# Opening of the kernel: order of the first weight and x loads, the split of the first two panels, the four forget-gate products and their PSUM tiles

A Trainium2 kernel in Tile, reviewed for correctness before it was run.

## The reference

~~~python
import math
import jax, jax.numpy as jnp
from jax import lax
import numpy as np
D_MODEL = 1024
BATCH = 1
SEQ = 512
DEPTH = 1
CHUNK = 64
Q_BLOCK = 128
N_MEM = 256
MIX_WIDTH = D_MODEL
FOX_WIDTH = MIX_WIDTH // 2
HGRN_WIDTH = MIX_WIDTH - FOX_WIDTH
FOX_HEAD_DIM = 64
FOX_HEADS = FOX_WIDTH // FOX_HEAD_DIM
HGRN_KEY_DIM = 128
HGRN_HEADS = HGRN_WIDTH // HGRN_KEY_DIM
HGRN_VAL_DIM = HGRN_WIDTH // HGRN_HEADS
X_HEADS = 4
X_HEAD_DIM = D_MODEL // X_HEADS
D_FF = 4 * D_MODEL
EPS = 1e-6
SPLITS = (FOX_WIDTH, FOX_WIDTH, FOX_WIDTH, FOX_HEADS, HGRN_WIDTH, HGRN_WIDTH, HGRN_WIDTH, HGRN_WIDTH)
IN_COLS = sum(SPLITS)
kernel_name = "hymba_fox_hgrn2_memory_block"
def rmsnorm(x, g):
    xf = x.astype(jnp.float32)
    y = xf * lax.rsqrt(jnp.mean(xf * xf, axis=-1, keepdims=True) + EPS)
    return (y * g.astype(jnp.float32)).astype(x.dtype)
def fox_attention(q, k, v, log_f):
    b_, h_, s_, d_ = q.shape
    nb = s_ // Q_BLOCK
    scale = 1.0 / math.sqrt(d_)
    F = jnp.cumsum(log_f, axis=-1)
    qb = q.reshape(b_, h_, nb, Q_BLOCK, d_).transpose(2, 0, 1, 3, 4)
    Fb = F.reshape(b_, h_, nb, Q_BLOCK).transpose(2, 0, 1, 3)
    pos = jnp.arange(s_, dtype=jnp.int32).reshape(nb, Q_BLOCK)
    key_pos = jnp.arange(s_, dtype=jnp.int32)
    def block(args):
        qi, Fi, pi = args
        s = jnp.einsum('bhqd,bhkd->bhqk', qi, k).astype(jnp.float32) * scale
        s = s + Fi[..., None] - F[:, :, None, :]
        mask = pi[:, None] >= key_pos[None, :]
        s = jnp.where(mask, s, -jnp.inf)
        p = jax.nn.softmax(s, axis=-1)
        return jnp.einsum('bhqk,bhkd->bhqd', p.astype(v.dtype), v)
    out = lax.map(block, (qb, Fb, pos))
    return out.transpose(1, 2, 0, 3, 4).reshape(b_, h_, s_, d_)
def hgrn2_chunkwise(q, f_logit, i, lb):
    b_, s_, _ = q.shape
    n_c = s_ // CHUNK
    def heads(t, d):
        return t.astype(jnp.float32).reshape(b_, n_c, CHUNK, HGRN_HEADS, d).transpose(1, 0, 3, 2, 4)
    lbh = lb.astype(jnp.float32).reshape(HGRN_HEADS, 1, HGRN_KEY_DIM)
    f = lbh + (1.0 - lbh) * jax.nn.sigmoid(heads(f_logit, HGRN_KEY_DIM))
    kk = 1.0 - f
    g = jnp.log(f)
    qq = jax.nn.silu(heads(q, HGRN_KEY_DIM))
    ii = heads(i, HGRN_VAL_DIM)
    causal = jnp.tril(jnp.ones((CHUNK, CHUNK), dtype=bool))
    def step(state, inp):
        qc, kc, ic, gc = inp
        bcum = jnp.cumsum(gc, axis=2)
        diff = bcum[:, :, :, None, :] - bcum[:, :, None, :, :]
        decay = jnp.exp(jnp.where(causal[:, :, None], diff, -jnp.inf))
        attn = jnp.einsum('bhtd,bhsd,bhtsd->bhts', qc, kc, decay)
        intra = jnp.einsum('bhts,bhsv->bhtv', attn, ic)
        inter = jnp.einsum('bhtd,bhdv->bhtv', qc * jnp.exp(bcum), state)
        b_last = bcum[:, :, -1]
        k_dec = kc * jnp.exp(b_last[:, :, None, :] - bcum)
        new_state = jnp.exp(b_last)[..., None] * state + jnp.einsum('bhsd,bhsv->bhdv', k_dec, ic)
        return new_state, intra + inter
    s0 = jnp.zeros((b_, HGRN_HEADS, HGRN_KEY_DIM, HGRN_VAL_DIM), jnp.float32)
    _, outs = lax.scan(step, s0, (qq, kk, ii, g))
    return outs.transpose(1, 0, 3, 2, 4).reshape(b_, s_, HGRN_HEADS, HGRN_VAL_DIM)
def memory_cross_attention(h, mem_n, w_q, w_kv, w_o):
    b_, s_, _ = h.shape
    m_ = mem_n.shape[1]
    q = (h @ w_q).reshape(b_, s_, X_HEADS, X_HEAD_DIM)
    kv = mem_n @ w_kv
    k, v = jnp.split(kv, 2, axis=-1)
    k = k.reshape(b_, m_, X_HEADS, X_HEAD_DIM)
    v = v.reshape(b_, m_, X_HEADS, X_HEAD_DIM)
    s = jnp.einsum('bshd,bmhd->bhsm', q, k).astype(jnp.float32) / math.sqrt(X_HEAD_DIM)
    p = jax.nn.softmax(s, axis=-1)
    o = jnp.einsum('bhsm,bmhd->bshd', p.astype(v.dtype), v).reshape(b_, s_, D_MODEL)
    return o @ w_o
def setup_inputs(seed: int = 0) -> dict:
    key = jax.random.key(seed)
    ks = jax.random.split(key, 20)
    nrm = lambda k, shape, s: jax.random.normal(k, shape, jnp.float32) * s
    gain = lambda k, shape: 1.0 + 0.02 * jax.random.normal(k, shape, jnp.float32)
    return {
        "x": nrm(ks[0], (BATCH, SEQ, D_MODEL), 1.0),
        "mem": nrm(ks[1], (BATCH, N_MEM, D_MODEL), 1.0),
        "norm_mix_g": gain(ks[2], (DEPTH, D_MODEL)),
        "w_in": nrm(ks[3], (DEPTH, D_MODEL, IN_COLS), D_MODEL ** -0.5),
        "fox_f_bias": 1.0 + 0.1 * jax.random.normal(ks[4], (DEPTH, FOX_HEADS), jnp.float32),
        "hgrn_lb_logits": nrm(ks[5], (DEPTH + 1, HGRN_WIDTH), 0.1),
        "hgrn_norm_g": gain(ks[6], (DEPTH, HGRN_VAL_DIM)),
        "w_out": nrm(ks[7], (DEPTH, MIX_WIDTH, D_MODEL), MIX_WIDTH ** -0.5),
        "norm_x_g": gain(ks[8], (DEPTH, D_MODEL)),
        "norm_mem_g": gain(ks[9], (DEPTH, D_MODEL)),
        "w_xq": nrm(ks[10], (DEPTH, D_MODEL, D_MODEL), D_MODEL ** -0.5),
        "w_xkv": nrm(ks[11], (DEPTH, D_MODEL, 2 * D_MODEL), D_MODEL ** -0.5),
        "w_xo": nrm(ks[12], (DEPTH, D_MODEL, D_MODEL), D_MODEL ** -0.5),
        "norm_ff_g": gain(ks[13], (DEPTH, D_MODEL)),
        "w1": nrm(ks[14], (DEPTH, D_MODEL, D_FF), D_MODEL ** -0.5),
        "w2": nrm(ks[15], (DEPTH, D_FF, D_MODEL), D_FF ** -0.5),
        "final_norm_g": gain(ks[16], (D_MODEL,)),
    }
def reference(x, mem, norm_mix_g, w_in, fox_f_bias, hgrn_lb_logits, hgrn_norm_g, w_out,
              norm_x_g, norm_mem_g, w_xq, w_xkv, w_xo, norm_ff_g, w1, w2, final_norm_g):
    b_, s_, _ = x.shape
    lbs = jnp.cumsum(jax.nn.softmax(hgrn_lb_logits.astype(jnp.float32), axis=0), axis=0)
    split_idx = list(np.cumsum(SPLITS)[:-1])
    h = x
    for l in range(DEPTH):
        hn = rmsnorm(h, norm_mix_g[l])
        proj = hn @ w_in[l]
        fq, fk, fv, ff, gq, gf, gi, gg = jnp.split(proj, split_idx, axis=-1)
        to_heads = lambda t: t.reshape(b_, s_, FOX_HEADS, FOX_HEAD_DIM).transpose(0, 2, 1, 3)
        log_f = jax.nn.log_sigmoid((ff + fox_f_bias[l]).astype(jnp.float32)).transpose(0, 2, 1)
        fox_out = fox_attention(to_heads(fq), to_heads(fk), to_heads(fv), log_f)
        fox_out = fox_out.transpose(0, 2, 1, 3).reshape(b_, s_, FOX_WIDTH)
        rec = hgrn2_chunkwise(gq, gf, gi, lbs[l])
        rec = rmsnorm(rec, hgrn_norm_g[l]) * jax.nn.silu(
            gg.astype(jnp.float32).reshape(b_, s_, HGRN_HEADS, HGRN_VAL_DIM))
        rec = rec.reshape(b_, s_, HGRN_WIDTH).astype(h.dtype)
        h = h + jnp.concatenate([fox_out, rec], axis=-1) @ w_out[l]
        mem_n = rmsnorm(mem, norm_mem_g[l])
        h = h + memory_cross_attention(rmsnorm(h, norm_x_g[l]), mem_n, w_xq[l], w_xkv[l], w_xo[l])
        u = rmsnorm(h, norm_ff_g[l]) @ w1[l]
        h = h + jnp.square(jax.nn.relu(u)) @ w2[l]
    return rmsnorm(h, final_norm_g)
_drawn_inputs = setup_inputs
def setup_inputs(seed=0):
    import zlib
    import numpy as np
    out = dict(_drawn_inputs(seed))
    spreads = {}
    factors = {'norm_mix_g': 3.644,
     'fox_f_bias': 2.781,
     'hgrn_lb_logits': 8.0,
     'hgrn_norm_g': 6.769,
     'norm_x_g': 8.0,
     'norm_mem_g': 8.0,
     'norm_ff_g': 11.574,
     'final_norm_g': 8.212}
    for name, (base, spread) in spreads.items():
        noise = np.random.default_rng([zlib.crc32(name.encode()), seed]).standard_normal(out[name].shape)
        drawn = base * np.exp(spread * noise) if base else spread * noise
        out[name] = __import__('jax').numpy.asarray(drawn.astype(out[name].dtype))
    for name, factor in factors.items():
        out[name] = (out[name] * factor).astype(out[name].dtype)
    return out
~~~

## The kernel before

This version passed the check below.

Parts that the change does not touch are left out, as marked.

~~~python
from collections import deque
from contextlib import ExitStack, nullcontext
import concourse.bass as bass
import concourse.tile as tile
from concourse import mybir
from concourse._compat import with_exitstack
from concourse.masks import make_identity
F32 = mybir.dt.float32
R = mybir.dt.float32r
U8 = mybir.dt.uint8
AF = mybir.ActivationFunctionType
ALU = mybir.AluOpType
AX = mybir.AxisListType
P = 128
S = 512
NT = S // P
D = 1024
KC = D // P
M = 256
WT = 256
FH = 8
FD = 64
DFF = 4096
HG = 512
EPS = 1e-6
ZL, ZN = 1, 2
H1, H2, B0 = 1.0, 1.6, 3.0
GF = 5
WARM = 6
# ... lines 30 to 34 left out
NEG = -3.0e38
# ... lines 36 to 57 left out
):
# ... lines 59 to 63 left out
    s3p = ctx.enter_context(tc.tile_pool(name="s3p", bufs=3))
    wrp = ctx.enter_context(tc.tile_pool(name="wrp", bufs=2))
    whp = ctx.enter_context(tc.tile_pool(name="whp", bufs=4))
    wlp = ctx.enter_context(tc.tile_pool(name="wlp", bufs=4))
    ap_ = ctx.enter_context(tc.tile_pool(name="ap", bufs=3))
    a4p = ctx.enter_context(tc.tile_pool(name="a4p", bufs=4))
    s4p = ctx.enter_context(tc.tile_pool(name="s4p", bufs=12))
    k4p = ctx.enter_context(tc.tile_pool(name="k4p", bufs=4))
    q2p = ctx.enter_context(tc.tile_pool(name="q2p", bufs=2))
    t3p = ctx.enter_context(tc.tile_pool(name="t3p", bufs=2))
    t2p = ctx.enter_context(tc.tile_pool(name="t2p", bufs=10))
    smp = ctx.enter_context(tc.tile_pool(name="smp", bufs=16))
    cp = ctx.enter_context(tc.tile_pool(name="cp", bufs=1))
    drp = ctx.enter_context(tc.tile_pool(name="drp", bufs=1, space=bass.MemoryType.DRAM))
    mmp = ctx.enter_context(tc.tile_pool(name="mmp", bufs=3, space=bass.MemoryType.PSUM))
    pvp = ctx.enter_context(tc.tile_pool(name="pvp", bufs=1, space=bass.MemoryType.PSUM))
    scp = ctx.enter_context(tc.tile_pool(name="scp", bufs=2, space=bass.MemoryType.PSUM))
    trp = ctx.enter_context(tc.tile_pool(name="trp", bufs=2, space=bass.MemoryType.PSUM))
    def act_tile(name):
        return ap_.tile([P, KC, S], R, tag="act", name=name)
    def s4(shape, name, dt=F32):
        return s4p.tile([P] + shape, dt, tag="s4", name=name)
    def k4(shape, name, dt=F32):
        return k4p.tile([P] + shape, dt, tag="k4", name=name)
    def a4(name, dt=R):
        return a4p.tile([P, 2, S], dt, tag="a4", name=name)
    def q2(name, dt=R):
        return q2p.tile([P, 2, S], dt, tag="q2", name=name)
    def t3(name):
        return t3p.tile([P, S], F32, tag="t3", name=name)
    def t2(name, dt=F32, shape=(S,)):
        return t2p.tile([P] + list(shape), dt, tag="t2", name=name)
    def sm(n, name):
        if n > 8:
            return s3p.tile([P, n], F32, tag="s3", name=name, padded_shape=[P, 32])
        return smp.tile([P, n], F32, tag="sm", name=name, padded_shape=[P, 8])
    def mm(name, shape=(S,)):
        return mmp.tile([P] + list(shape), F32, tag="mm", name=name)
    def pvt(name):
        return pvp.tile([P, S], F32, tag="pv", name=name)
    def sc(name, shape=(S,)):
        return scp.tile([P] + list(shape), F32, tag="sc", name=name)
    def tr(name, shape=(S,)):
        return trp.tile([P] + list(shape), F32, tag="tr", name=name)
    def f(a):
        return a.bitcast(F32)
    def panel(w, n0):
        return [(slice(0, WT), w[:, n0 : n0 + WT].rearrange("(k p) n -> p k n", p=P))]
    specs = []
    for n0 in (2056, 2312, 1544, 1800, 2568, 2824, 3080, 3336):
        specs.append(panel(w_in, n0))
    specs[4].append((slice(WT, WT + FH), w_in[:, 1536:1544].rearrange("(k p) n -> p k n", p=P)))
    def pair(p):
        return [
            (slice(0, P), w_in[:, p * P : (p + 1) * P].rearrange("(k p) n -> p k n", p=P)),
            (slice(P, 2 * P), w_in[:, 512 + p * P : 512 + (p + 1) * P].rearrange("(k p) n -> p k n", p=P)),
        ]
    xv = [panel(w_xkv, D + j * WT) for j in range(4)]
    specs += [pair(0), panel(w_in, 1024), pair(1), *xv[0:V0], pair(2), panel(w_in, 1024 + WT), pair(3), *xv[V0:]]
    for j in range(4):
        specs.append(panel(w_xkv, j * WT))
    for w, js in ((w_out, range(4)), (w_xq, range(4)), (w_xo, (0, 2, 1, 3))):
        for j in js:
            specs.append(panel(w, j * WT))
    NG = DFF // HG
    stream = []
    state, later = {"used": 0, "then": None}, []
    UW, UK = WT + FH, KC // 2
    def new_parts(shape, name):
        pad = [P, UK * (UW + FH)]
        hi = whp.tile([P, shape[0] * shape[1]], R, tag="wh", name=f"wh{name}", padded_shape=pad)
        lo = wlp.tile([P, shape[0] * shape[1]], R, tag="wl", name=f"wl{name}", padded_shape=pad)
        return [t.rearrange("p (k n) -> p k n", k=shape[0]) for t in (hi, lo)]
    def split_of(hi, lo, raw):
        def split(what="hl"):
            if "h" in what:
                ac.activation(hi, raw, AF.Copy)
            if "l" in what:
                ve.tensor_tensor(lo, raw, f(hi), ALU.subtract)
        return split
    def load_unit(name, spec, ks, parts=1, between=None):
        nw = max(sl.stop for sl, _ in spec)
        hi, lo = new_parts([UK, nw], name)
        raw_ = wrp.tile([P, UK * nw], F32, tag="wr", name=f"wr{name}", padded_shape=[P, UK * UW])
        raw_ = raw_.rearrange("p (k n) -> p k n", k=UK)
        nk = UK // parts
        splits = []
        for q in range(parts):
            qs, src_ks = slice(q * nk, (q + 1) * nk), slice(ks.start + q * nk, ks.start + (q + 1) * nk)
            for sl, src in spec:
                load = nc.sync.dma_start(raw_[:, qs, sl], src[:, src_ks, :])
                if between is not None:
                    tc.keep_in_program_order(load)
            if between is not None:
                between(q)
            splits.append(split_of(hi[:, qs, :], lo[:, qs, :], raw_[:, qs, :]))
        return (hi, lo), splits
    def load_next(parts=2, between=None):
        i = len(stream)
        if i >= len(specs):
            return []
        units, splits = [], []
        for n in range(2):
            note = None if between is None else (lambda q, n=n: between(n * parts // 2 + q))
            unit, some = load_unit(f"{i}{'ab'[n]}", specs[i], slice(n * UK, (n + 1) * UK), parts // 2, note)
            units.append(unit)
            splits += some
        stream.append(tuple([u[x] for u in units] for x in range(2)))
        return splits
    def next_panel():
        while len(stream) < min(state["used"] + 2, len(specs)):
            for half, split in enumerate(load_next()):
                with ahead(PW), ExitStack() as order:
                    for ins in last_copy[-2:] if len(stream) == 10 else ():
                        order.enter_context(tc.issue_after(ins))
                    if (len(stream), half) == (12, 1):
                        later.append(split)
                    else:
                        split()
        if state["used"] == len(specs) - 1:
            state["then"]()
        r = stream[state["used"]]
        state["used"] += 1
        return r
    def chunk(t, k, sl):
        if isinstance(t, list):
            n = KC // len(t)
            return t[k // n][:, k % n, sl]
        return t[:, k, sl]
    def gemm_fm(ps, wt, col, ahi, alo, n=S, order=range(KC), begun=False):
        whi, wlo = wt
        sl = slice(col, col + P)
        for n_, k in enumerate(order):
            hi, lo = chunk(ahi, k, slice(0, n)), chunk(alo, k, slice(0, n))
            wh, wl = chunk(whi, k, sl), chunk(wlo, k, sl)
            te.matmul(ps, wh, hi, start=n_ == 0 and not begun, stop=False)
            te.matmul(ps, wh, lo, start=False, stop=False)
            te.matmul(ps, wl, hi, start=False, stop=n_ == len(order) - 1)
            yield 3 * n / 2400
    def gemm_tm(ps, wt, ahi, alo, tb, nk=KC):
        whi, wlo = wt
        sl = slice(tb * P, (tb + 1) * P)
        for k in range(nk):
            hi, lo = chunk(ahi, k, sl), chunk(alo, k, sl)
            n = whi[0].shape[2]
            wh, wl = chunk(whi, k, slice(0, n)), chunk(wlo, k, slice(0, n))
            te.matmul(ps, hi, wh, start=k == 0, stop=False)
            te.matmul(ps, hi, wl, start=False, stop=False)
            te.matmul(ps, lo, wh, start=False, stop=k == nk - 1)
            yield 3 * n / 2400
    def ahead(n):
        return tc.high_priority(offset=n) if n else nullcontext()
    class Fill:
        def __init__(self):
            self.q = deque()
            self.credit = 0.0
        def add(self, gen, name=None):
            self.q.append((gen, name))
        def step(self):
            gen, _ = self.q[0]
            try:
                return next(gen)
            except StopIteration:
                self.q.popleft()
                return 0.0
        def run(self, us):
            self.credit += us
            while self.credit > 0 and self.q:
                self.credit -= self.step()
            if not self.q:
                self.credit = 0.0
        def until(self, name):
# ... lines 236 to 238 left out
    def zipped(a, b, lead):
        for n, c in enumerate(a):
            yield c
            if n >= lead and (n - lead) % ZN == 0:
                yield next(b, 0.0)
        yield from b
    def fill_rest(fl):
        while fl.q:
            yield fl.step()
    fill = Fill()
    def run_now(gen):
        for _ in gen:
            pass
    ctx.enter_context(tc.manual_schedule(engines={mybir.EngineType.PE}))
    ident = cp.tile([P, P], F32, name="ident")
    make_identity(nc, ident)
    xt = ap_.tile([P, NT, D], F32, tag="act", name="xt")
    gmr = t2("gmr", F32, (P,))[0:KC, :]
    ac.dma_start(gmr, norm_mix_g[0].rearrange("(k p) -> k p", p=P))
    def load_x(g, n=WT, queue=ac):
        gs = slice(g, g + n)
        return queue.dma_start(xt[:, :, gs], x[:, gs].rearrange("(t p) n -> p t n", p=P))
    ones = cp.tile([P, 1], F32, name="ones")
    ve.memset(ones, 1.0)
    load_x(0, P, nc.sync)
    load_x(P, P)
    tc.keep_in_program_order(ac.activation(xt[:, 0, WT : WT + 1], ones, AF.Copy))
    def x_behind(part):
        if part < 3:
            tc.keep_in_program_order(load_x((part + 1) * WT, queue=nc.sync))
    first = load_next(4, x_behind)
    rows = t2("rows", F32, (P,))[0:33, :]
    for r, src in ((0, norm_x_g), (8, norm_mem_g), (16, norm_ff_g)):
        nc.sync.dma_start(rows[r : r + 8, :], src[0].rearrange("(k p) -> k p", p=P))
    nc.sync.dma_start(rows[24:25, :], hgrn_norm_g)
    nc.sync.dma_start(rows[25:33, :], hgrn_lb_logits.rearrange("r (k p) -> (r k) p", p=P))
    zero = t2("zero", mybir.dt.bfloat16)
    ve.memset(zero, 0.0)
    warm = pvt("warm")
    for _ in range(WARM):
        te.matmul(warm, zero[:, 0:P], zero, start=True, stop=True)
    mhalf = cp.tile([P, 8], F32, name="mhalf")
    ve.memset(mhalf, -0.5)
    def rstd_of(ms, n, name, r=None):
        e = sm(n, name + "e")
        gp.tensor_scalar(e, ms, 1.0, EPS, op0=ALU.mult, op1=ALU.add)
        if r is None:
            r = sm(n, name)
        gp.tensor_tensor(r, e, mhalf[:, 0:n], op=ALU.pow)
        return r
    last_copy = []
    def norm_rows(t, name):
# ... lines 291 to 296 left out
        with tc.issue_after(last_copy[-1]) if name == "m0" else nullcontext():
            ve.tensor_scalar(t, t, r, None, op0=ALU.mult)
    def norm_T(src, g, hi, lo, n, name, cs):
        for c in cs:
            ps = tr(f"{name}t{c}", (n,))
            for tb in range(n // P):
                te.transpose(ps[:, tb * P : (tb + 1) * P], src(tb, c), ident)
            hc, lc = chunk(hi, c, slice(0, n)), chunk(lo, c, slice(0, n))
            ac.activation(hc, ps, AF.Identity, scale=g[:, c : c + 1])
            ve.scalar_tensor_tensor(lc, ps, g[:, c : c + 1], f(hc), op0=ALU.mult, op1=ALU.subtract)
    mlev = (1, 2, 4, 8, 16, 32, 64)
    mku = cp.tile([P, 2, 6, 32], U8, name="mku")
    for half in range(2):
        mkf = t2(f"mkf{half}", F32, (6, 64))
        gp.memset(mkf, 1.0)
        for li, m in enumerate(mlev[:-1]):
            v = mkf[:, li, :].rearrange("p (b m) -> p b m", m=m)
            nb = 64 // m
# ... lines 315 to 318 left out
        gp.tensor_copy(mku[:, half], mkf[:, :, 0:32])
    id64 = cp.tile([P, 64], F32, name="id64")
    gp.tensor_tensor(id64, ident[:, 0:64], ident[:, 64:128], op=ALU.add)
    tri = cp.tile([P, 2, P], F32, name="tri")
    gp.memset(tri, 1.0)
    gp.affine_select(out=tri[:, 0, :], in_=tri[:, 0, :], compare_op=ALU.is_ge, fill=0.0, base=0, pattern=[[1, P]], channel_multiplier=-1)
    hn_hi, hn_lo = act_tile("hn_hi"), act_tile("hn_lo")
    fb = cp.tile([P, FH], F32, name="fb")
    gp.dma_start(fb, fox_f_bias[0].partition_broadcast(P))
    xTd = drp.tile([4, P, 2, S], F32, name="xTd")
    park = {}
    ms0 = sm(NT, "ms0")
    gv = cp.tile([P, 33], F32, name="gv")
    lmx, lden = sm(4, "lmx"), sm(4, "lden")
    le = cp.tile([P, 2, 4], F32, name="le")
    lb, oml = cp.tile([P, 4], F32, name="lb"), cp.tile([P, 4], F32, name="oml")
    xps = {}
    def x_T(c):
        xps[c] = (tr, sc, pvt)[(0, 0, 1, 1, 2, 0, 0, 1)[c]](f"xn{c}")
        for tb in range(NT):
            te.transpose(xps[c][:, tb * P : (tb + 1) * P], xt[:, tb, c * P : (c + 1) * P], ident)
    def x_hi(c):
        ac.activation(hn_hi[:, c, :], xps[c], AF.Identity, scale=g_mix[:, c : c + 1])
    def x_lo(c):
        ve.scalar_tensor_tensor(hn_lo[:, c, :], xps[c], g_mix[:, c : c + 1], f(hn_hi[:, c, :]), op0=ALU.mult, op1=ALU.subtract)
    def x_park(c):
        part, new_ = c // 2, c // 2 not in park
        if new_:
            park[part] = s4([2, S], f"xT{part}")
        dst = park[part][:, c % 2, :]
        if c % 2 == 0:
            ac.activation(dst, xps[c], AF.Copy)
        else:
            ve.tensor_copy(dst, xps[c])
        if not new_:
            gp.dma_start(xTd[part], park[part])
    def x_sq(tb):
        junk = s4([D], f"x0j{tb}")
        if tb < 2:
            ac.activation(junk, xt[:, tb, :], AF.Square, scale=1.0 / 32.0, accum_out=ms0[:, tb : tb + 1])
        else:
            ve.tensor_tensor_reduce(out=junk, in0=xt[:, tb, :], in1=xt[:, tb, :], scale=1.0 / D, scalar=0.0, op0=ALU.mult, op1=ALU.add, accum_out=ms0[:, tb : tb + 1])
    gmp = pvt("gmp")[:, 0:KC]
    te.transpose(gmp, gmr, ident[0:KC, 0:KC])
    g_mix = cp.tile([P, KC], F32, name="g_mix")
    with tc.manual_schedule(engines={mybir.EngineType.Activation, mybir.EngineType.DVE}):
        ve.tensor_copy(g_mix, gmp)
        x_T(0)
        x_T(1)
        first[0]()
        x_hi(0)
        x_lo(0)
        x_hi(1)
        x_lo(1)
        wt0 = stream[0]
        state["used"] = 1
        gfps = [mm(f"gf{i}") for i in range(2)]
        for part in ("hh", "lh", "hl"):
            for i, ps in enumerate(gfps):
                w, a = (wt0["hl".index(part[0])][0][:, 0, i * P : (i + 1) * P], (hn_hi, hn_lo)["hl".index(part[1])][:, 0, :])
                te.matmul(ps, w, a, start=part == "hh", stop=False)
        gfg = [gemm_fm(gfps[i], wt0, i * P, hn_hi, hn_lo, order=range(1, KC), begun=True) for i in range(2)]
        second = []
        def l_soft():
            gps = sc("gps", (33,))
            te.transpose(gps, rows, ident[0:33, 0:33])
            ve.tensor_copy(gv, gps)
            ve.tensor_tensor(lmx, gv[:, 25:29], gv[:, 29:33], ALU.max)
            ve.tensor_tensor(le, gv[:, 25:33].rearrange("p (r k) -> p r k", r=2), lmx.unsqueeze(1).to_broadcast([P, 2, 4]), ALU.subtract)
            ac.activation(le, le, AF.Exp)
            ve.tensor_tensor(lden, le[:, 0, :], le[:, 1, :], ALU.add)
            ve.reciprocal(lden, lden)
            ve.tensor_tensor(lb, le[:, 0, :], lden, ALU.mult)
            ve.tensor_scalar(oml, lb, -1.0, 1.0, op0=ALU.mult, op1=ALU.add)
        jobs = (
            (first[1],),
            (lambda: x_park(0), lambda: x_park(1), first[2]),
            (first[3], lambda: second.extend(load_next())),
            (lambda: x_sq(0), lambda: x_park(3)),
            (lambda: x_park(2), lambda: second[0]("h"), lambda: x_sq(2)),
            (lambda: x_sq(1), lambda: second[0]("l"), lambda: x_sq(3)),
            (lambda: second[1]("hl"), l_soft),
            (),
        )
        for c in range(KC):
            for g in gfg if c else ():
                next(g)
            if c + 2 < KC:
                x_T(c + 2)
                x_hi(c + 2)
                x_lo(c + 2)
            for job in jobs[c]:
                job()
        for g in gfg:
            assert next(g, None) is None
        x_park(7)
        wt1 = stream[1]
        state["used"] = 2
        third = load_next()
        gfps.append(mm("gf2"))
        gf2 = gemm_fm(gfps[2], wt1, 0, hn_hi, hn_lo)
        for _ in range(GF):
            next(gf2)
        r0 = cp.tile([P, NT], F32, name="r0")
        rstd_of(ms0, NT, "r0", r0)
        pb = sc("rbc")
        for tb in range(NT):
            te.matmul(pb[:, tb * P : (tb + 1) * P], r0[:, tb : tb + 1].to_broadcast([P, P]), ident, start=True, stop=True)
        rbc = cp.tile([P, S], F32, name="rbc")
        ve.tensor_copy(rbc, pb)
        run_now(gf2)
        gfps.append(mm("gf3"))
        gf3 = gemm_fm(gfps[3], wt1, P, hn_hi, hn_lo)
        Fg, Mv, Sa, Ag = [], [], [], []
        for hp in range(2):
            Fg.append(s4([2, S], f"F{hp}"))
            Mv.append(s4([2, S], f"mov{hp}"))
            Sa.append(s4([2, S], f"sta{hp}"))
        def kt_(h):
            return (Sa, Mv)[h % 2][h // 2][:, h % 2, :]
        def qt_(h):
            return (Mv, Sa)[h % 2][h // 2][:, h % 2, :]
        sg = [t2(f"sg{h}") for h in range(4)]
        def gate(h):
            ve.tensor_tensor(sg[h], gfps[h], rbc, ALU.mult)
            ac.activation(sg[h], sg[h], AF.Sigmoid)
        def forget(h):
            F_ = Fg[h // 2][:, h % 2, :]
            ac.activation(F_, sg[h], AF.Identity, scale=oml[:, h : h + 1], bias=lb[:, h : h + 1])
            ac.activation(kt_(h), F_, AF.Identity, scale=-1.0, bias=1.0)
        x_park(4)
        x_park(6)
        gate(0)
        gate(1)
        x_park(5)
        third[0]()
        third[1]()
        run_now(gf3)
        gate(2)
        for h in range(3):
            forget(h)
    g_x, g_mem, g_ff, g_h = gv[:, 0:8], gv[:, 8:16], gv[:, 16:24], gv[:, 24:25]
    gate(3)
    forget(3)
    for hp in range(2):
        wt = next_panel()
        for j in range(2):
            h = 2 * hp + j
            ps = mm(f"gq{h}")
            run_now(gemm_fm(ps, wt, j * P, hn_hi, hn_lo))
            ve.tensor_tensor(qt_(h), ps, rbc, ALU.mult)
            ac.activation(qt_(h), qt_(h), AF.Silu)
    def proj_tm(dst, n0, func, name):
        wt = next_panel()
        for tp in range(2):
            ps = mm(f"{name}{n0}{tp}", (2, WT))
            for j in range(2):
                yield from gemm_tm(ps[:, j, :], wt, hn_hi, hn_lo, 2 * tp + j)
            for j in range(2):
                tb = 2 * tp + j
                ac.activation(dst(tb, n0), ps[:, j, :], func, scale=r0[:, tb : tb + 1])
    def rows_of(lst):
        return lambda tb, n0: lst[tb // 2][:, tb % 2, n0 : n0 + WT]
    iv = [s4([2, S], f"iv{t}") for t in range(2)]
    gg = []
# ... lines 484 to 486 left out
    def proj_if():
        wt = next_panel()
        for tb in range(NT):
            ps = mm(f"gi0{tb}", (WT + FH,))
            yield from gemm_tm(ps, wt, hn_hi, hn_lo, tb)
            ac.activation(iv[tb // 2][:, tb % 2, 0:WT], ps[:, 0:WT], AF.Identity, scale=r0[:, tb : tb + 1])
            ve.scalar_tensor_tensor(z3[:, tb, :], ps[:, WT : WT + FH], r0[:, tb : tb + 1], fb, op0=ALU.mult, op1=ALU.add)
    def new(lst, name):
        lst.extend((k4 if name == "gg" else s4)([2, S], f"{name}{t}") for t in range(2))
        return
        yield
    fill.add(proj_if(), "ff")
    fill.add(proj_tm(rows_of(iv), WT, AF.Identity, "gi"))
    fill.add(new(gg, "gg"))
    def out_gates(hp):
        wt = next_panel()
        for j in range(2):
            ps = mm(f"gg{2 * hp + j}")
            yield from gemm_fm(ps, wt, j * P, hn_hi, hn_lo)
            ve.tensor_tensor(gg[hp][:, j, :], ps, rbc, ALU.mult)
            ac.activation(gg[hp][:, j, :], gg[hp][:, j, :], AF.Silu)
# ... lines 508 to 510 left out
    for hp in range(2):
        Ac.append(t2(f"Ac{hp}", F32, (8, 64)))
        for j in range(2):
            h = 2 * hp + j
            ps = sc(f"dg{h}", (4, 64))
            for c in range(NT):
                for o in (0, 64):
                    cs = slice(c * P + o, c * P + o + 64)
                    te.matmul(ps[o : o + 64, c, :], kt_(h)[:, cs], qt_(h)[:, cs], start=True, stop=True)
            ve.tensor_tensor(Ac[hp][:, 4 * j : 4 * j + 4, :], ps, id64.unsqueeze(1).to_broadcast([P, 4, 64]), ALU.mult)
            gp.tensor_tensor(qt_(h), qt_(h), Fg[hp][:, j, :], op=ALU.mult)
        fill.run(2 * F1)
    Ft = cp.tile([P, NT, FH], F32, name="Ft")
    Fd = drp.tile([FH, S], F32, name="Fd")
# ... lines 525 to 535 left out
    def gate_sums():
        pF = tr("pF", (32,))
        te.matmul(pF, tri[:, 0, :], lf, start=True, stop=False)
        te.matmul(pF[:, FH:32], tri[:, 1, :], pre[:, 0:24], start=False, stop=True)
        ve.tensor_copy(Ft, pF.rearrange("p (t h) -> p t h", h=FH))
    def gate_rows():
        pFr = tr("pFr")
        for tb in range(NT):
            te.transpose(pFr[0:FH, tb * P : (tb + 1) * P], Ft[:, tb, :], ident)
# ... lines 545 to 549 left out
    for li, m in enumerate(mlev):
# ... lines 551 to 558 left out
        for hp in range(2):
            M_ = Mv[hp]
            mix = t2(f"mix{hp}{m}", F32, (NT, P))
            mv_ = halves(mix.rearrange("p c t -> p (c t)"), m)
            with ahead(P5):
                ac.activation(mv_[:, :, 0, :], halves(kt_(2 * hp), m)[:, :, 0, :], AF.Copy)
                last_copy.append(ac.activation(mv_[:, :, 1, :], halves(qt_(2 * hp + 1), m)[:, :, 1, :], AF.Copy).ins)
            w = 64 if m == 64 else 32
            ps = sc(f"lv{hp}{m}", (NT, 2, w))
            lvs.append(ps)
            for c in range(NT):
                for o in range(0, P, 2 * w):
                    rhs = bass.AP(M_.tensor, M_.offset + c * P + o + m, [list(M_.ap[0]), [S - m, 2], [2 * m, w // m], [1, m]])
                    te.matmul(ps[o : o + 2 * w, c].rearrange("p u (b m) -> p u b m", m=m), mix[:, c, o : o + 2 * w], rhs, start=True, stop=True)
        for hp in range(2):
            F_, ps = Fg[hp], lvs[hp]
# ... lines 575 to 589 left out
            else:
                A_ = s4([8, P], f"A{hp}")
# ... lines 592 to 595 left out
                with ahead(P5):
                    for r in (lo_, hi_):
                        ac.activation(A_[r, :, r], Ac[hp][r], AF.Copy)
                    ve.tensor_copy(A_[lo_, 0:4, hi_], ps[lo_, :, 0, :])
                    last_copy.append(ve.tensor_copy(A_[hi_, 4:8, lo_], ps[hi_, :, 1, :]).ins)
        fill.run(2 * F2)
    fq, fk = {}, {}
    def fox_proj(p):
        wt = next_panel()
        fqt = q2(f"q{p}")
        fq[p] = [fqt[:, j, :] for j in range(2)]
        ps = mm(f"pq{p}")
        yield from gemm_fm(ps, wt, 0, hn_hi, hn_lo)
        t = t3(f"qs{p}")
        ve.scalar_tensor_tensor(t, ps, 0.125, rbc, op0=ALU.mult, op1=ALU.mult)
        for j in range(2):
# ... lines 612 to 616 left out
        for j in range(2):
            gp.memset(f(kl[64 - 64 * j : 128 - 64 * j, j, :]), 0.0)
        ps = mm(f"pk{p}")
        yield from gemm_fm(ps, wt, P, hn_hi, hn_lo)
        t = t3(f"ks{p}")
        ve.tensor_tensor(t, ps, rbc, ALU.mult)
        for j in range(2):
# ... lines 624 to 630 left out
    for hp in range(2):
        pa = tr(f"pa{hp}", (NT, P))
        for c in range(NT):
            te.transpose(pa[:, c, :], Ag[hp][:, 4 + c, :], ident)
        ac.activation(Ag[hp][:, 4:8, :], pa, AF.Copy)
        fill.run(F4)
    def new_fv():
        t = s4([NT, WT], f"fv{len(fvt)}")
        fvt.append(t)
        return lambda tb, n0: t[:, tb, :]
    fill.add(proj_tm(new_fv(), 0, AF.Identity, "fv"), "fv0")
    fF = {}
# ... lines 643 to 653 left out
    mxr, mxf = act_tile("mxr"), {}
    St = None
    pending = None
    def to_mix(c, rec):
        cs = slice(c * P, (c + 1) * P)
        pr = tr(f"pr{c}", (4, P))
        for h in range(4):
            te.transpose(pr[:, h, :], rec[:, h, :], ident)
# ... lines 662 to 667 left out
    for c in range(NT):
        cs = slice(c * P, (c + 1) * P)
        it = iv[c // 2][:, c % 2, :].rearrange("p (h v) -> p h v", v=P)
        if c < NT - 1:
            pk = tr(f"pk{c}", (4, P))
            for h in range(4):
                te.transpose(pk[:, h, :], kt_(h)[:, cs], ident)
            kt = t2(f"kt{c}", F32, (4, P))
            ac.activation(kt, pk, AF.Copy)
        po = sc(f"po{c}", (4, P))
        for h in range(4):
            te.matmul(po[:, h, :], Ag[h // 2][:, (h % 2) * 4 + c, :], it[:, h, :], start=h == 0, stop=c == 0, skip_group_check=True)
        if c > 0:
            for h in range(4):
                te.matmul(po[:, h, :], qt_(h)[:, cs], St[:, h, :], start=False, stop=True, skip_group_check=True)
        with ahead(P1):
            hs = sm(4, f"hs{c}")
# ... lines 685 to 691 left out
        if c < NT - 1:
            pst = sc(f"pst{c}", (4, P))
            for h in range(4):
                te.matmul(pst[:, h, :], kt[:, h, :], it[:, h, :], start=True, stop=True)
            with ahead(P2):
                Sn = t2(f"S{c}", F32, (4, P))
# ... lines 698 to 705 left out
        if c == MT - 1:
            tc.keep_in_program_order(ac.activation(sm(1, "exp0"), ones, AF.Exp))
        if c == MT:
            load_mem(1)
        if c == NF:
            fox_rows(0)
        if pending is not None:
            to_mix(*pending)
        pending = (c, rec)
        fill.run(H2)
    me_hi, me_lo, xvh, xvl, kTh, kTl = [], [], [], [], [], []
    def mem_T():
        me_hi.extend(s4([4, M], f"meh{t}", R) for t in range(2))
        me_lo.extend(s4([4, M], f"mel{t}", R) for t in range(2))
        for c in range(KC):
            norm_T(lambda tb, c: mt[tb][:, c * P : (c + 1) * P], g_mem, me_hi, me_lo, M, "mn", (c,))
            yield 0.25
    def mem_v(j):
        wt = next_panel()
        if j == 0:
            xvh.extend(s4([D], f"xvh{t}", R) for t in range(2))
            xvl.extend(s4([D], f"xvl{t}", R) for t in range(2))
        ps = mm(f"xv{j}", (2, WT))
        js = slice(j * WT, (j + 1) * WT)
        for t in range(2):
            yield from gemm_tm(ps[:, t, :], wt, me_hi, me_lo, t)
# ... lines 732 to 734 left out
    def mem_k(j):
        wt = next_panel()
        kT = k4([2, 2, M], f"kT{j}", R)
        ps = mm(f"xk{j}", (2, M))
        for i in range(2):
            yield from gemm_fm(ps[:, i, :], wt, i * P, me_hi, me_lo, M)
        ac.activation(kT[:, 0], ps, AF.Copy)
        ve.tensor_tensor(kT[:, 1], ps, f(kT[:, 0]), ALU.subtract)
# ... lines 743 to 754 left out
    def fox_scores(u):
# ... lines 756 to 758 left out
        kh, kl = fk[p]
        ps = sc(f"ps{h}{tb}")
        te.matmul(ps[:, 0:n], fq[p][j][:, ts_], kh[:, j, 0:n], start=True, stop=False)
        te.matmul(ps[:, 0:n], fq[p][j][:, ts_], kl[:, j, 0:n], start=False, stop=True)
        with ahead(P3):
            b = prob[u][:, 0:n]
# ... lines 765 to 768 left out
            ve.reciprocal(den, den)
            ends[u] = exp.ins, ve.tensor_scalar(b, b, den, None, op0=ALU.mult).ins
    def fox_T(u):
        p, tb, j = u
        h, n = 2 * p + j, (tb + 1) * P
        pt = tr(f"pt{h}{tb}")
        for sb in range(tb + 1):
            ss = slice(sb * P, (sb + 1) * P)
            te.transpose(pt[:, ss], prob[u][:, ss], ident)
        if (tb, j) == (0, 0):
            held_T[p, 0] = a4(f"pta{p}", F32)
        elif (tb, j) == (1, 0):
            held_T[p, 1] = t2(f"ptb{p}", F32, (2, 2 * P))
        with ahead(P4):
# ... lines 783 to 790 left out
    def fox_out(p):
        pv = pvt(f"pv{p}")
        for tb in range(NT):
            ts_ = slice(tb * P, (tb + 1) * P)
# ... lines 795 to 812 left out
    for n in range(len(units) + LAG):
        if n < len(units):
            p, tb, j = units[n]
            if (tb, j) == (0, 0):
                fill.until(f"proj{p}")
                if p == 0:
                    fill.add(zipped(fox_proj(1), mem_T(), ZL), "proj1")
                    for i in range(V0):
                        fill.add(mem_v(i))
                elif p == 1:
                    fill.add(fox_proj(2), "proj2")
                    fill.add(proj_tm(new_fv(), WT, AF.Identity, "fv"), "fv256")
                elif p == 2:
                    fill.until("fv256")
                    fill.add(fox_proj(3), "proj3")
                    for i in range(V0, 4):
                        fill.add(mem_v(i))
                    for i in range(4):
                        fill.add(mem_k(i))
            if (tb, j) == (3, 0) and p < 3:
                fox_rows(p + 1)
            if n == 2:
# ... lines 835 to 841 left out
        fill.run(A1 + A2)
        if n >= LAG and units[n - LAG][1:] == (NT - 1, 1):
            fox_out(units[n - LAG][0])
        if 1 <= n <= len(units):
# ... lines 846 to 852 left out
    def hTc(c):
        return hT[c // 2][:, c % 2, :]
    run_now(fill_rest(fill))
    load_hT()
    def residual(src_hi, src_lo, g, dst_hi, dst_lo, name, ssq, order, nlast, after=None):
        ps_, gens = {}, {}
        def open_(c):
            if c % 2 == 0:
                open_.wt = next_panel()
            ps_[c] = mm(f"{name}{c}")
            gens[c] = gemm_fm(ps_[c], open_.wt, (c % 2) * P, src_hi, src_lo, order=order)
        def early():
            for c in range(3):
                open_(c)
                for _ in range(KC - nlast):
                    yield next(gens[c])
        def rest():
            for c in range(KC):
                if c not in gens:
                    open_(c)
                yield from gens[c]
# ... lines 874 to 879 left out
                else:
                    sq = t2(f"{name}sq{c}")
                    gp.tensor_tensor(sq, hc, hc, op=ALU.mult)
                    gp.tensor_tensor(ssq, ssq, sq, op=ALU.add)
                if after is not None and c > 0:
                    after(c - 1)
        return early, rest
# ... lines 887 to 916 left out
    r16 = cp.tile([P, NT], F32, name="r16")
# ... lines 918 to 971 left out
    HS = S // 2
    PAIRS = ("24", "75", "63")
    XO = {}
# ... lines 975 to 989 left out
    def features(src_hi, src_lo):
# ... lines 991 to 998 left out
        def early():
            for c in seq[0:3]:
                open_(c)
                for _ in range(KC - 2):
                    yield next(gens[c])
        def put(pair, k, src):
            hi, lo = [XO[pair, k // 2, part][:, :, k % 2, :] for part in "hl"]
            ac.activation(hi, src, AF.Copy)
# ... lines 1007 to 1059 left out
    PRODUCTS = {"u": ("1", "2", "5", "6", "7", "3", "4"), "d": ("1", "2", "6", "5", "7", "3", "4")}
    def products(kind, g):
        return PRODUCTS["d" if (kind, g) == ("u", 0) else kind]
    RAW = {"1": "a1", "2": "b1", "6": "a1", "5": "c1", "7": "a2", "3": "b2", "4": "b1"}
    QUAD = {"a1": (0, 0), "a2": (0, 1), "b2": (1, 1), "b1": (1, 0)}
# ... lines 1065 to 1072 left out
    def parts_of(kind):
        return 4 if kind == "u" else 2
    def load_raw(kind, g, role, source=None):
        if g >= NG:
            return
# ... lines 1078 to 1131 left out
    def prep(kind, g, name):
# ... lines 1133 to 1140 left out
        if seven(kind, g):
            behind(kind, g, name)
    def unit(*key):
        while key not in units:
            prep(*unit_q.popleft())
# ... lines 1146 to 1169 left out
    def first_units():
        ws = [wrp.tile([P, UK * UW], F32, tag="wr", name=f"us{i}")[:, 0:D] for i in range(2)]
# ... lines 1172 to 1182 left out
    wq = ap_.tile([P, 4, D], F32, tag="act", name="wq")
# ... lines 1184 to 1188 left out
    def up(g, name):
        whi, wlo = unit("u", g, name)
        if name == "1":
            banks["u"] = pvp.tile([P, 2, HS], F32, tag="pv", name=f"uU{g}")
# ... lines 1193 to 1250 left out
    r2 = cp.tile([P, 2, NT], F32, name="r2")
# ... lines 1252 to 1266 left out
    PLAN = {
# ... lines 1268 to 1376 left out
    gfin = wrp.tile([P, UK * UW], F32, tag="wr", name="gfin")[:, 0:D]
# ... lines 1378 to 1388 left out
_INS = ['x', 'mem', 'norm_mix_g', 'w_in', 'fox_f_bias', 'hgrn_lb_logits', 'hgrn_norm_g', 'w_out', 'norm_x_g', 'norm_mem_g', 'w_xq', 'w_xkv', 'w_xo', 'norm_ff_g', 'w1', 'w2', 'final_norm_g']
_OUTS = [((1, 512, 1024), 'float32')]
def kernel(**inputs):
# ... lines 1392 to 1398 left out
    for name in _INS:
        a = _np.ascontiguousarray(inputs[name])
        arrays[f"in_{name}_dram"] = a
        args.append(nc.dram_tensor(f"in_{name}_dram", a.shape, _mybir.dt.from_np(a.dtype), kind="ExternalInput").ap())
    for i, (shape, dtype) in enumerate(_OUTS):
        dt = _mybir.dt.from_np(_np.dtype(dtype))
        args.append(nc.dram_tensor(f"out_{i}_dram", shape, dt, kind="ExternalOutput").ap())
# ... lines 1406 to 1411 left out
~~~

## The change

The opening is reworked so that the tensor engine starts earlier and stalls less. The first halves of panels 0 and 1 are loaded in small parts between the pieces of x, with the very first weight chunk rounded on the vector engine. All four forget-gate products then advance together as each transposed x chunk arrives, three in the "mm" banks and the fourth in the "pv" bank. The x transposes alternate in pairs between the "tr" and "sc" banks, while parking, squares, splits and the small lower-bound softmax are placed as jobs between chunks.

~~~diff
--- before.py
+++ after.py
@@ -137,36 +137,33 @@
     def split_of(hi, lo, raw):
         def split(what="hl"):
             if "h" in what:
                 ac.activation(hi, raw, AF.Copy)
+            elif "v" in what:
+                ve.tensor_copy(hi, raw)
             if "l" in what:
                 ve.tensor_tensor(lo, raw, f(hi), ALU.subtract)
         return split
-    def load_unit(name, spec, ks, parts=1, between=None):
+    def open_unit(name, spec, ks, parts):
         nw = max(sl.stop for sl, _ in spec)
         hi, lo = new_parts([UK, nw], name)
         raw_ = wrp.tile([P, UK * nw], F32, tag="wr", name=f"wr{name}", padded_shape=[P, UK * UW])
         raw_ = raw_.rearrange("p (k n) -> p k n", k=UK)
         nk = UK // parts
-        splits = []
+        loads, splits = [], []
         for q in range(parts):
             qs, src_ks = slice(q * nk, (q + 1) * nk), slice(ks.start + q * nk, ks.start + (q + 1) * nk)
-            for sl, src in spec:
-                load = nc.sync.dma_start(raw_[:, qs, sl], src[:, src_ks, :])
-                if between is not None:
-                    tc.keep_in_program_order(load)
-            if between is not None:
-                between(q)
+            loads.append(lambda qs=qs, src_ks=src_ks: [nc.sync.dma_start(raw_[:, qs, sl], src[:, src_ks, :]) for sl, src in spec])
             splits.append(split_of(hi[:, qs, :], lo[:, qs, :], raw_[:, qs, :]))
-        return (hi, lo), splits
-    def load_next(parts=2, between=None):
+        return (hi, lo), loads, splits
+    def load_next():
         i = len(stream)
         if i >= len(specs):
             return []
         units, splits = [], []
         for n in range(2):
-            note = None if between is None else (lambda q, n=n: between(n * parts // 2 + q))
-            unit, some = load_unit(f"{i}{'ab'[n]}", specs[i], slice(n * UK, (n + 1) * UK), parts // 2, note)
+            unit, loads, some = open_unit(f"{i}{'ab'[n]}", specs[i], slice(n * UK, (n + 1) * UK), 1)
+            loads[0]()
             units.append(unit)
             splits += some
         stream.append(tuple([u[x] for u in units] for x in range(2)))
         return splits
@@ -262,12 +259,24 @@
     ve.memset(ones, 1.0)
     load_x(0, P, nc.sync)
     load_x(P, P)
     tc.keep_in_program_order(ac.activation(xt[:, 0, WT : WT + 1], ones, AF.Copy))
-    def x_behind(part):
-        if part < 3:
-            tc.keep_in_program_order(load_x((part + 1) * WT, queue=nc.sync))
-    first = load_next(4, x_behind)
+    def load_in_turn(load):
+        for ins in load if isinstance(load, list) else [load]:
+            tc.keep_in_program_order(ins)
+    def first_unit(i, n):
+        return open_unit(f"{i}{'ab'[n]}", specs[i], slice(n * UK, (n + 1) * UK), (UK, 2)[i] if n == 0 else 2)
+    ups0 = [first_unit(i, 0) for i in range(2)]
+    (u0, load0, split0), (u1, load1, split1) = ups0
+    load_in_turn(load0[0]())
+    load_in_turn(load0[1]())
+    load_in_turn(load1[0]())
+    load_in_turn(load_x(WT, queue=nc.sync))
+    load_in_turn(load0[2]())
+    load_in_turn(load0[3]())
+    load_in_turn(load1[1]())
+    for g in (2, 3):
+        load_in_turn(load_x(g * WT, queue=nc.sync))
     rows = t2("rows", F32, (P,))[0:33, :]
     for r, src in ((0, norm_x_g), (8, norm_mem_g), (16, norm_ff_g)):
         nc.sync.dma_start(rows[r : r + 8, :], src[0].rearrange("(k p) -> k p", p=P))
     nc.sync.dma_start(rows[24:25, :], hgrn_norm_g)
@@ -333,9 +342,9 @@
     le = cp.tile([P, 2, 4], F32, name="le")
     lb, oml = cp.tile([P, 4], F32, name="lb"), cp.tile([P, 4], F32, name="oml")
     xps = {}
     def x_T(c):
-        xps[c] = (tr, sc, pvt)[(0, 0, 1, 1, 2, 0, 0, 1)[c]](f"xn{c}")
+        xps[c] = (tr, sc)[c // 2 % 2](f"xn{c}")
         for tb in range(NT):
             te.transpose(xps[c][:, tb * P : (tb + 1) * P], xt[:, tb, c * P : (c + 1) * P], ident)
     def x_hi(c):
         ac.activation(hn_hi[:, c, :], xps[c], AF.Identity, scale=g_mix[:, c : c + 1])
@@ -363,23 +372,23 @@
     g_mix = cp.tile([P, KC], F32, name="g_mix")
     with tc.manual_schedule(engines={mybir.EngineType.Activation, mybir.EngineType.DVE}):
         ve.tensor_copy(g_mix, gmp)
         x_T(0)
-        x_T(1)
-        first[0]()
+        split0[0]("v")
         x_hi(0)
+        split0[0]("l")
+        split0[1]("h")
         x_lo(0)
-        x_hi(1)
-        x_lo(1)
-        wt0 = stream[0]
-        state["used"] = 1
-        gfps = [mm(f"gf{i}") for i in range(2)]
-        for part in ("hh", "lh", "hl"):
-            for i, ps in enumerate(gfps):
-                w, a = (wt0["hl".index(part[0])][0][:, 0, i * P : (i + 1) * P], (hn_hi, hn_lo)["hl".index(part[1])][:, 0, :])
-                te.matmul(ps, w, a, start=part == "hh", stop=False)
-        gfg = [gemm_fm(gfps[i], wt0, i * P, hn_hi, hn_lo, order=range(1, KC), begun=True) for i in range(2)]
-        second = []
+        gfps = [mm(f"gf{i}") for i in range(3)] + [pvt("gf3")]
+        halves_ = [[[u0[x]], [u1[x]]] for x in range(2)]
+        def products(i, k, parts=("hh", "hl", "lh")):
+            for part in parts:
+                w = chunk(halves_["hl".index(part[0])][i // 2], k, slice(i % 2 * P, i % 2 * P + P))
+                a = (hn_hi, hn_lo)["hl".index(part[1])][:, k, :]
+                te.matmul(gfps[i], w, a, start=(k, part) == (0, "hh"), stop=k == KC - 1 and part == parts[-1])
+        def first_products(k, part):
+            for i in range(2):
+                products(i, k, (part,))
         def l_soft():
             gps = sc("gps", (33,))
             te.transpose(gps, rows, ident[0:33, 0:33])
             ve.tensor_copy(gv, gps)
@@ -389,47 +398,71 @@
             ve.tensor_tensor(lden, le[:, 0, :], le[:, 1, :], ALU.add)
             ve.reciprocal(lden, lden)
             ve.tensor_tensor(lb, le[:, 0, :], lden, ALU.mult)
             ve.tensor_scalar(oml, lb, -1.0, 1.0, op0=ALU.mult, op1=ALU.add)
+        def new_x(c):
+            x_T(c)
+            x_hi(c)
+            x_lo(c)
+        first_products(0, "hh")
+        x_T(1)
+        x_hi(1)
+        split0[1]("l")
+        x_lo(1)
+        first_products(0, "lh")
+        first_products(0, "hl")
+        split1[0]()
+        for part in ("hh", "lh", "hl"):
+            first_products(1, part)
+        later_units = []
+        def next_units():
+            for i in range(2):
+                unit, loads, splits = first_unit(i, 1)
+                for load in loads:
+                    load()
+                later_units.append((unit, splits))
+                for x in range(2):
+                    halves_[x][i].append(unit[x])
+        def last_split(i, q):
+            return lambda: later_units[i][1][q]()
+        def third_panel():
+            stream.extend(tuple(halves_[x][i] for x in range(2)) for i in range(2))
+            state["used"] = 2
+            third.extend(load_next())
+        third = []
         jobs = (
-            (first[1],),
-            (lambda: x_park(0), lambda: x_park(1), first[2]),
-            (first[3], lambda: second.extend(load_next())),
-            (lambda: x_sq(0), lambda: x_park(3)),
-            (lambda: x_park(2), lambda: second[0]("h"), lambda: x_sq(2)),
-            (lambda: x_sq(1), lambda: second[0]("l"), lambda: x_sq(3)),
-            (lambda: second[1]("hl"), l_soft),
-            (),
+            (lambda: x_park(0), lambda: x_park(1), split0[2], split0[3]),
+            (split1[1], next_units, lambda: x_park(3)),
+            (lambda: x_park(2), lambda: x_sq(0), lambda: x_sq(2)),
+            (last_split(0, 0), last_split(1, 0), lambda: x_sq(1), lambda: x_sq(3)),
+            (lambda: x_park(5), last_split(0, 1), last_split(1, 1)),
+            (third_panel, l_soft),
         )
-        for c in range(KC):
-            for g in gfg if c else ():
-                next(g)
-            if c + 2 < KC:
-                x_T(c + 2)
-                x_hi(c + 2)
-                x_lo(c + 2)
-            for job in jobs[c]:
-                job()
-        for g in gfg:
-            assert next(g, None) is None
-        x_park(7)
-        wt1 = stream[1]
-        state["used"] = 2
-        third = load_next()
-        gfps.append(mm("gf2"))
-        gf2 = gemm_fm(gfps[2], wt1, 0, hn_hi, hn_lo)
-        for _ in range(GF):
-            next(gf2)
+        for pair in range(3):
+            ks = (2 * pair, 2 * pair + 1)
+            for k in ks if pair else ():
+                products(0, k)
+                products(1, k)
+            for n, k in enumerate(ks):
+                new_x(k + 2)
+                products(2, k)
+                products(3, k)
+                for job in jobs[2 * pair + n]:
+                    job()
         r0 = cp.tile([P, NT], F32, name="r0")
         rstd_of(ms0, NT, "r0", r0)
+        for i in range(2):
+            products(i, 6)
         pb = sc("rbc")
         for tb in range(NT):
             te.matmul(pb[:, tb * P : (tb + 1) * P], r0[:, tb : tb + 1].to_broadcast([P, P]), ident, start=True, stop=True)
         rbc = cp.tile([P, S], F32, name="rbc")
         ve.tensor_copy(rbc, pb)
-        run_now(gf2)
-        gfps.append(mm("gf3"))
-        gf3 = gemm_fm(gfps[3], wt1, P, hn_hi, hn_lo)
+        for i in range(2):
+            products(i, 7)
+        for i in range(2, 4):
+            for k in (6, 7):
+                products(i, k)
         Fg, Mv, Sa, Ag = [], [], [], []
         for hp in range(2):
             Fg.append(s4([2, S], f"F{hp}"))
             Mv.append(s4([2, S], f"mov{hp}"))
@@ -446,20 +479,19 @@
             F_ = Fg[h // 2][:, h % 2, :]
             ac.activation(F_, sg[h], AF.Identity, scale=oml[:, h : h + 1], bias=lb[:, h : h + 1])
             ac.activation(kt_(h), F_, AF.Identity, scale=-1.0, bias=1.0)
         x_park(4)
+        third[0]()
         x_park(6)
+        x_park(7)
         gate(0)
         gate(1)
-        x_park(5)
-        third[0]()
         third[1]()
-        run_now(gf3)
         gate(2)
+        gate(3)
         for h in range(3):
             forget(h)
     g_x, g_mem, g_ff, g_h = gv[:, 0:8], gv[:, 8:16], gv[:, 16:24], gv[:, 24:25]
-    gate(3)
     forget(3)
     for hp in range(2):
         wt = next_panel()
         for j in range(2):
~~~

## The check

The check is the build for the chip, then a run in the instruction-level simulator with its race detector on. The run must end, and the outputs must be finite and agree with the reference within bounds. The ways it can end:

A. it passes
B. a data race: two accesses to the same memory (SBUF, PSUM or DRAM) that nothing orders, a PSUM bank conflict among them
C. a semaphore race: a wait that different increments can meet, or an increment or clear that is not ordered with a wait and can change what the wait sees
D. deadlock or hang: instructions wait on each other for ever, whether the build finds the cycle, the simulator stops, or the run times out
E. NaN or inf turns up in an output or on the way
F. wrong values: finite, but they differ from the reference by more than the check allows
G. a read of memory that was never written or still holds another tile's data, or an access out of bounds
H. the build refuses the kernel: no space, an operand or instruction that the hardware rules do not allow, or a check of the builder such as low-precision accumulation
I. the chip stops the program with an error

## The review, before the run

**PSUM slots, the riskiest area.** The pools hold mm 3, pv 1, sc 2 and tr 2 banks, which is all eight.

- `gfps = [mm(...) x3] + [pvt("gf3")]` takes mm entirely, and takes pv after `gmp` has been copied to `g_mix`. Each product has its own bank. `start` is set only at `(0, "hh")`, so no group clears another. Safe.
- `xps[c] = (tr, sc)[c // 2 % 2]` puts xn0, xn1, xn4, xn5 in tr and xn2, xn3, xn6, xn7 in sc. An xn tile is released only after `x_hi`, `x_lo` and `x_park` have all read it.
- xn4 and xn5 reuse the slots of xn0 and xn1, both parked in `jobs[0]`. Safe.
- xn6 and xn7 reuse the slots of xn2 (parked in `jobs[2]`) and xn3 (parked in `jobs[1]`). Safe.
- From `new_x(7)` onward both sc slots are held by xn6 and xn7. Their last readers are `x_park(6)` and `x_park(7)`, which stand far below, after `rbc` and `x_park(4)`.
- `jobs[5]` then runs `l_soft`, whose first line is `gps = sc("gps", (33,))`. That is a third live sc tile on two slots.

**Can anything free a slot in time?** Activation and DVE are under `tc.manual_schedule`, so each issues in program order.

- `x_park(6)` is an ACT copy. It stands behind `ac.activation(le, le, AF.Exp)`, which needs `gv`, which needs `gps`.
- `x_park(7)` is a DVE copy. It stands behind `ve.tensor_copy(gv, gps)`.
- So the transpose into `gps` waits for a slot, and both instructions that could free one wait behind readers of `gps`. Even if PE were free to reorder, the cycle would remain.
- `pb = sc("rbc")` also precedes both parks, so moving `l_soft` alone would leave a second cycle: the gates read `rbc`, but `x_park(7)` on DVE already stands behind `ve.tensor_copy(rbc, pb)`, and `x_park(6)` on ACT stands behind `x_park(4)` and a split only. In that case ACT could still free xn6, so `gps` is the certain block.
- The early `x_park(5)` frees a tr slot, which neither `gps` nor `rbc` uses.
- The old layout kept xn4 in pv and xn5, xn6 in tr. Only xn7 was in sc when `gps` asked, so one sc slot was free.

**Weight slots.** wrp has 2: wr0a and wr1a. All their splits precede `next_units`. wr0b and wr1b are fully split in `jobs[3]` and `jobs[4]`, before `third_panel`. whp and wlp have 4 each: 0a, 1a, 0b, 1b. Panel 2 waits for the products of k below 4, all earlier on PE. Safe.

**Split readiness.** k=0 and k=1 of panel 0 are each split before the first products that read them. `split1[0]` precedes `products(2, 0)`. The `last_split(., 0)` calls precede k=4 and 5, and the `last_split(., 1)` calls precede k=6 and 7. Safe.

**Indexing.** `chunk` with a one-element list uses n=8, and only k=0 and 1 are read then. After `next_units` the list has two units and n=4. Safe.

**SBUF s4 and t2.** s4 has 12 slots; the four square scratch tiles and the parked tiles are released as they finish. Parks 3/2 and 5/4 run in swapped order, but the DMA goes out only with the second of each pair. Safe.

**Loads.** The one-column ACT write to `xt` and the later x load of that column form a tracked write-after-write. Semaphores are generated. Safe.

**Names.** `products` is redefined later, after all uses of this one. The loop variable `pair` replaces a function that is already finished with. Safe.

**Numerics.** The only new kind of step is `ve.tensor_copy(hi, raw)` into float32r, with `lo` formed from the stored `hi`. The three products match the earlier ones.

Least trusted: the sc tag between `new_x(7)` and `x_park(6)`. The build should report the slot cycle.

Chances: A 4, B 1, C 0, D 91, E 0, F 1, G 1, H 2, I 0.

Forecast: D.

## The result

The version deadlocked.

~~~text
DeadlockException: Deadlock detected!
Tile gps_399 (needed by I-400, InstMatmult from kernel.py::393) is waiting for a slot of tag 'sc' of pool 'scp' (bufs=2); all of that tag's slots are held by xn6_359, xn7_378.
Tile wr3a_483 (needed by I-484, InstDMACopy from kernel.py::155) is waiting for a slot of tag 'wr' of pool 'wrp' (bufs=2); all of that tag's slots are held by wr2a_393, wr2b_397.
If the tiles on a line above must be live at the same time, raise bufs= for their tag or give some of them another tag.
  line 1438, in kernel: with _tile.TileContext(nc) as tc:
~~~

## The repair

A later version passed the same check. Against the failing version:

~~~diff
--- before.py
+++ after.py
@@ -429,19 +429,19 @@
             state["used"] = 2
             third.extend(load_next())
         third = []
         jobs = (
             (lambda: x_park(0), lambda: x_park(1), split0[2], split0[3]),
             (split1[1], next_units, lambda: x_park(3)),
             (lambda: x_park(2), lambda: x_sq(0), lambda: x_sq(2)),
             (last_split(0, 0), last_split(1, 0), lambda: x_sq(1), lambda: x_sq(3)),
             (lambda: x_park(5), last_split(0, 1), last_split(1, 1)),
-            (third_panel, l_soft),
+            (lambda: x_park(7), lambda: x_park(6), third_panel, l_soft),
         )
         for pair in range(3):
             ks = (2 * pair, 2 * pair + 1)
             for k in ks if pair else ():
                 products(0, k)
                 products(1, k)
             for n, k in enumerate(ks):
                 new_x(k + 2)
                 products(2, k)
@@ -475,20 +475,18 @@
         def gate(h):
             ve.tensor_tensor(sg[h], gfps[h], rbc, ALU.mult)
             ac.activation(sg[h], sg[h], AF.Sigmoid)
         def forget(h):
             F_ = Fg[h // 2][:, h % 2, :]
             ac.activation(F_, sg[h], AF.Identity, scale=oml[:, h : h + 1], bias=lb[:, h : h + 1])
             ac.activation(kt_(h), F_, AF.Identity, scale=-1.0, bias=1.0)
         x_park(4)
         third[0]()
-        x_park(6)
-        x_park(7)
         gate(0)
         gate(1)
         third[1]()
         gate(2)
         gate(3)
         for h in range(3):
             forget(h)
     g_x, g_mem, g_ff, g_h = gv[:, 0:8], gv[:, 8:16], gv[:, 16:24], gv[:, 24:25]
     forget(3)
~~~

## Which parts matter

Each of these was run through the same check:

- only the part of the repair at lines 438 to 438 (from `(third_panel, l_soft),`) of the failing version: deadlocked, as before
- only the part of the repair at lines 484 to 485 (from `x_park(6)`) of the failing version: produced NaN or inf ("NonfiniteError: xTd_197 has 131072 nan elements, 100%")

## Why

The fault is a slot cycle in the two-bank PSUM pool `scp` (tag "sc", `bufs=2`).

**Code order.** The holders come first. The new line `xps[c] = (tr, sc)[c // 2 % 2](f"xn{c}")` puts xn2, xn3, xn6 and xn7 in sc. In the `pair` loop with `pair` = 2, `new_x(6)` runs at k = 4 and `new_x(7)` at k = 5. xn2 and xn3 were parked in `jobs[2]` and `jobs[1]`, so xn6 and xn7 take both slots.

The waiter comes next. `jobs[5]` is `(third_panel, l_soft)`, and `l_soft` opens with `gps = sc("gps", (33,))`, first written by `te.transpose(gps, rows, ident[0:33, 0:33])`. That is the matmult the tool names as waiting.

The last readers of the holders come last. `x_park(6)` and `x_park(7)` stand after the loop, after `rbc` and after `x_park(4)`.

**The cycle.** Activation and DVE are under `tc.manual_schedule`, so each keeps code order.

- `x_park(7)` is a DVE copy. It stands behind `ve.tensor_copy(gv, gps)`, which needs the waiting transpose.
- `x_park(6)` is an ACT copy. It stands behind `ac.activation(le, le, AF.Exp)`, whose input is computed from `gv`.

The transpose therefore waits for a slot that only these two copies can release, and both copies wait for the transpose. The tool's list of holders, `xn6_359, xn7_378`, agrees.

**What the change did.** Before it, xn6 was in tr and only xn7 was in sc when `l_soft` asked. `x_park(7)` already followed `l_soft` then, but one sc slot was free. Moving xn6 to sc while leaving its park late used up that slot.

**The second tool line.** wr2a and wr2b are the raw halves of the panel loaded by `third_panel`. Their splits, `third[0]()` and `third[1]()`, come after `l_soft` on the same two ordered engines. wr3a is requested by the first `next_panel()` after the block. This is a consequence of the first cycle: the repair leaves those lines alone and passes.

**The repair.** It calls `x_park(7)` and `x_park(6)` at the front of `jobs[5]`, before `third_panel` and `l_soft`, and deletes the two late calls. Both sc tiles now have their last reader before `gps` is written, so the slots really become free. This is a cure by order; no check was silenced.

Both parts are needed, as the runs show.

- With only the early calls added, the build deadlocked as before. The late calls still read xn6 and xn7, so the tiles were still held past `l_soft`.
- With only the late calls removed, the kernel got past the deadlock and produced NaN in `xTd_197`. Chunks 6 and 7 were never parked, so `xTd[3]` was never stored. 128 × 2 × 512 = 131072 elements is exactly one part of `xTd`. The lines that read it back are left out.

No line of the repair is unrelated.

**Not settled.** Parking only one of xn6 and xn7 early might suffice, since `gps` needs one slot; not run. Moving `l_soft` behind the parks is also not run.

## On a chip

No program came out of the build, so nothing reached a chip. If the same order were issued with the slot waits as semaphores, it would hang: the Trainium skill's PSUM page says the ScalarE and VectorE queues are strict FIFO, so neither park could pass the instruction ahead of it that waits, directly or through `gv`, on `gps`. That is inferred from the page and the code; no run on a chip is shown.

## The review in hindsight

The review was right in both letter and place. The deciding step was to follow each xn tile to its last reader instead of stopping at `x_lo`: "a third live sc tile on two slots". It then checked, for each ordered engine separately, that `x_park(6)` and `x_park(7)` stood behind a reader of `gps` or an instruction that depends on one. The tool named the same waiter and the same two holders.

One passage is flawed. On `rbc` it says "moving `l_soft` alone would leave a second cycle", and in the next sentence that "ACT could still free xn6". Both cannot hold. In the code, nothing on Activation ahead of `x_park(6)` needs `rbc`, so ACT could release xn6 and `rbc` would get its slot; that variant was not run. The forecast does not rest on this passage.

The weight-slot paragraph stopped at `third_panel` and did not follow wr2a and wr2b to `third[0]()` and `third[1]()`, so the second line of the tool message was not foreseen. That line is a consequence of the first.

## What to carry to other kernels

When a tile moves to another PSUM tag, list every tile of that tag in order of first write and put each one's last reader beside it; a late copy-out holds the slot as much as the first use does. With engines held in program order, check whether the instruction that would free the slot stands behind a reader of the tile that wants it, or behind an instruction that depends on such a reader. When a copy-out is moved earlier, remove the late call as well: here the early call alone still deadlocked, and removing the late call alone left a DRAM part unwritten.
